# A change to a kernel

A Trainium2 kernel in raw Bass. Each change is traced through the code before it is run; then its result is given, and at the end why.

## The inputs

From the reference program:

~~~python
D_MODEL = 1024
BATCH = 1
SEQ = 1024
DEPTH = 1
DEC_BATCH = 8
DEC_SEQ = 4
PAST_LEN = 8192
PAGE_SIZE = 128
D_MIX = 2 * D_MODEL
D_SSM = D_MIX // 2
SSM_HEAD_DIM = 64
SSM_HEADS = D_SSM // SSM_HEAD_DIM
SSM_GROUPS = 2
HEADS_PER_GROUP = SSM_HEADS // SSM_GROUPS
SSM_STATE = 128
CONV_K = 4
C_CONV = D_SSM + 2 * SSM_GROUPS * SSM_STATE
SSD_CHUNK = 128
D_SG = D_MIX - D_SSM
SG_CHUNK = 128
SG_HEADS = 8
SG_HEAD_DIM = D_SG // SG_HEADS
IN_COLS = D_SSM + C_CONV + SSM_HEADS + 2 * D_SG
N_EXPERT_GROUPS = 4
EXPERTS_PER_GROUP = 8
N_EXPERTS = N_EXPERT_GROUPS * EXPERTS_PER_GROUP
TOP_K = 2
D_FF_EXPERT = D_MODEL // 2
MOE_BLOCK = 128
EPS = 1e-6
kernel_name = 'hymba_ssd_gmlp_hiermoe_step'
~~~

The reference program's inputs, by name, type and shape:

~~~text
x_prompt: float32 [1, 1024, 1024]
x_sample: float32 [8, 4, 1024]
state_conv: float32 [1, 8, 3, 1536]
state_ssm: float32 [1, 8, 2, 8, 64, 128]
norm_mix_w: float32 [1, 1024]
w_in: float32 [1, 1024, 4624]
conv_w: float32 [1, 4, 1536]
conv_b: float32 [1, 1536]
dt_bias: float32 [1, 16]
a_log: float32 [1, 16]
d_skip: float32 [1, 16]
ssm_norm_w: float32 [1, 1024]
sg_norm_w: float32 [1, 1024]
sg_w: float32 [1, 8, 128, 128]
sg_b: float32 [1, 8, 128]
w_out: float32 [1, 2048, 1024]
norm_ffn_w: float32 [1, 1024]
w_router_group: float32 [1, 1024, 4]
b_router_group: float32 [1, 4]
w_router_expert: float32 [1, 1024, 32]
b_router_expert: float32 [1, 32]
w_gate: float32 [1, 32, 1024, 512]
w_up: float32 [1, 32, 1024, 512]
w_down: float32 [1, 32, 512, 1024]
norm_final_w: float32 [1024]
~~~

## The kernel

This version passes the check below. Parts that the changes do not touch are left out, as marked.

~~~python
import math
from contextlib import ExitStack
import concourse.bass as bass
from concourse import mybir
ALU = mybir.AluOpType
ACT = mybir.ActivationFunctionType
AX = mybir.AxisListType
F32 = mybir.dt.float32
I32 = mybir.dt.int32
U32 = mybir.dt.uint32
F32R = mybir.dt.float32r
P = 128
D = 1024
KT = D // P
SEQ = 1024
DEC_B, DEC_S = 8, 4
TS = DEC_B * DEC_S
T = SEQ + TS
NT = SEQ // P
HEADS, HD, NSTATE, GROUPS = 16, 64, 128, 2
CONV_K = 4
C_CONV = D + 2 * GROUPS * NSTATE
SGH = 8
E, EG, EPG = 32, 4, 8
FF = D // 2
EPS = 1e-6
MAXBLK = -(-2 * T // P) + E
# ... lines 28 to 32 left out
CT_N = 12
N_TILES = 36
Q_Z, Q_V = 12, 20
def wait(eng, sem, value):
    if not (isinstance(value, int) and value <= 0):
        eng.wait_ge(sem, value)
def then_own(eng, ins, sem, value):
    ins.then_inc(sem, 1)
    eng.wait_ge(sem, value)
def rows_of(t):
    return TS if isinstance(t, int) and t == NT else P
def split_product(nc, acc, parts_l, parts_r, start, stop):
    (lh, ll), (rh, rl) = parts_l, parts_r
    nc.tensor.matmul(acc, lh, rh, start=start, stop=False)
    nc.tensor.matmul(acc, lh, rl, start=False, stop=False)
    return nc.tensor.matmul(acc, ll, rh, start=False, stop=stop)
# ... lines 49 to 53 left out
    def after(ins):
        done(ins)
        pool.wait_ge(C["const_made"], made[0])
    def select(t, pattern, base, mult, op=ALU.is_ge, fill=0.0):
        after(nc.gpsimd.affine_select(out=t, in_=t, compare_op=op, fill=fill, base=base, pattern=pattern,
                                      channel_multiplier=mult))
# ... lines 60 to 63 left out
    for name, step, mult, op in (("le", 1, -1, ALU.is_ge), ("lt", 1, -1, ALU.is_gt), ("gt", -1, 1, ALU.is_gt)):
# ... lines 65 to 88 left out
SMALL_AT = 152320
ARENA = 203904
TABLES_AT = 194560
PLACE_AT = SMALL_AT + 20480
GROUP = 3
def front(nc, A, S, C, bank):
    with ExitStack() as ctx:
        def sem(name):
            return ctx.enter_context(nc.semaphore(name))
        at = S["at"]
        used = [SMALL_AT]
        def own(name, shape, dt=F32):
            t = at(name, used[0], shape, dt)
            used[0] += -(-4 * math.prod(shape[1:]) // 32) * 32
            assert used[0] <= ARENA, (name, used[0])
            return t
# ... lines 105 to 145 left out
        tail = own("tail", [P, CT_N, DEC_B + 1, CONV_K - 1])
# ... lines 147 to 158 left out
        def late(name, shape):
            t = at(name, spare[0], shape)
            spare[0] += -(-4 * math.prod(shape[1:]) // 32) * 32
            assert spare[0] <= old_conv_at + 2464, name
            return t
# ... lines 164 to 182 left out
        hn = [at("hn0", SMALL_AT, [P, D]), at("hn1", SMALL_AT + 7168, [P, D])]
        junk = at("junk", SMALL_AT + 11264, [P, D])
# ... lines 185 to 198 left out
        zeroed, consts_done = sem("zeroed"), sem("consts_done")
        out_stored = sem("front_out_stored")
# ... lines 201 to 205 left out
        yo_used, yd_used, gated, y_rms, yn_ready = (sem(n) for n in ("yo_used", "yd_used", "gated", "y_rms", "yn_ready"))
# ... lines 207 to 213 left out
        late_loaded = sem("late_loaded")
# ... lines 215 to 224 left out
        tail_stored, dve_own, act_own = sem("tail_stored"), sem("dve_own"), sem("act_own")
# ... lines 226 to 240 left out
        def rows(t):
            return slice(t * P, t * P + rows_of(t))
        block = ctx.enter_context(nc.Block())
        @block.sync
        def _(sp):
            def load_w(q):
                sp.dma_start(w[q % 2][:], A["w_in_tiles"][q]).then_inc(w_loaded[q % 2], 16)
            def load_x(t):
                src = xs if t == NT else xp[rows(t), :]
# ... lines 250 to 439 left out
        def _(pe):
# ... lines 441 to 473 left out
            def turn(q):
# ... lines 475 to 479 left out
                for g in range(3):
# ... lines 481 to 486 left out
                    for s in range(4 if g < 2 else 1):
                        t = 4 * g + s
                        r = rows_of(t)
                        dst = bank[3 + g][:, s * P:(s + 1) * P] if t < NT else bank[5][0:TS, 384:512]
                        last = nc.tensor.transpose(dst, feat[j][:, t * P:t * P + r], C["ident"][:])
# ... lines 492 to 506 left out
                last = nc.tensor.transpose(bank[6][0:r, 32 * t:32 * t + 32], dt_raw[:, rows(t)], C["ident"][0:32, 0:32])
# ... lines 508 to 514 left out
            for q in range(3, Q_V):
# ... lines 516 to 529 left out
                if q == Q_Z + 3:
                    pe.wait_ge(seg_ready, 1)
                    acc = bank[6][0:TS, :].rearrange("p (h l) -> p h l", h=HEADS)
# ... lines 533 to 564 left out
                        last = nc.tensor.transpose(banks[half][:, q * P:q * P + r], y_t[0:r, k * P:(k + 1) * P], C["ident"][0:r, 0:r])
                    last.then_inc(yT_psum, 1)
            for i in range(NT):
# ... lines 568 to 577 left out
                def sums(quarters):
                    for q in quarters:
                        if q >= 2:
                            pe.wait_ge(seg_exp, 4 * i + q)
                        acc = bank[6 + q % 2][:].rearrange("p (h l) -> p h l", h=4)
                        nc.tensor.matmul(acc, gt_r[:], seg_h[:, 4 * q:4 * q + 4, :], start=True, stop=False)
                        nc.tensor.matmul(acc, gt_r[:], seg_l[:, 4 * q:4 * q + 4, :], start=False, stop=True).then_inc(seg_psum, 1)
                def diag(hd):
# ... lines 586 to 668 left out
                        last = nc.tensor.transpose(banks[half][:, q * P:q * P + r], hn[t % 2][0:r, k * P:(k + 1) * P], C["ident"][0:r, 0:r])
# ... lines 670 to 676 left out
            def counts(g):
                pe.wait_ge(assigned, g + 1)
                acc = bank[7][:, 0:E * (GROUP + 1)].rearrange("p (t e) -> p t e", e=E)
# ... lines 680 to 743 left out
                                last = nc.tensor.transpose(bank[6 + c // 4][0:TS, (c % 4) * P:(c % 4 + 1) * P], yoT_s[:, c, :], C["ident"][:])
# ... lines 745 to 773 left out
        def _(act):
            links = [0]
            S["act_own"] = act_own, links
            def after(ins):
                links[0] += 1
                then_own(act, ins, act_own, links[0])
            def norm_stats(t):
# ... lines 781 to 784 left out
                nc.scalar.activation(stat[j][0:r, 1:2], stat[j][0:r, 0:1], ACT.Sqrt, bias=C["eps"][0:r, :],
                                     scale=1.0 / D).then_inc(rms_done, 1)
# ... lines 787 to 1018 left out
        def _(dve):
            for j in range(2):
                nc.vector.memset(raw[j][:, 0:3], 0.0).then_inc(zeroed, 1)
            links = [0]
# ... lines 1023 to 1026 left out
            def after(ins):
                linked(ins)
                dve.wait_ge(dve_own, links[0])
# ... lines 1030 to 1094 left out
            def dt_begin():
                dve.wait_ge(dt_psum, NB3 + 1)
                got = bank[6][:, 0:32 * (NT + 1)].rearrange("p (t c) -> p t c", c=32)
# ... lines 1098 to 1196 left out
            for i in range(NT):
# ... lines 1198 to 1232 left out
                for g in range(GROUPS):
# ... lines 1234 to 1237 left out
                    ins = nc.vector.tensor_tensor(y[:, s], y[:, s], z[:, s], ALU.mult)
# ... lines 1239 to 1265 left out
            def finish_sg(t):
# ... lines 1267 to 1270 left out
                for q in range(2):
                    dve.wait_ge(sv_psum, 2 * t + q + 1)
                    hs = slice(4 * q, 4 * q + 4)
                    got = bank[6 + q][:].rearrange("p (h t) -> p h t", h=4)[:, :, 0:r]
                    if r == P:
                        ins = nc.vector.tensor_tensor(ysgt[:, hs, :], got, sgb[:, hs, :], ALU.add)
                    else:
                        for hh in range(4):
                            seqs = lambda s: s.rearrange("p (b s) -> p b s", s=DEC_S)
                            ins = nc.vector.tensor_tensor(seqs(ysgt[:, 4 * q + hh, 0:TS]), seqs(got[:, hh, :]),
# ... lines 1281 to 1327 left out
            def route(g):
                t0 = GROUP * g
                tiles = slice(t0, t0 + GROUP)
# ... lines 1331 to 1366 left out
            def gates(g):
                tiles = slice(GROUP * g, GROUP * (g + 1))
# ... lines 1369 to 1377 left out
                after(nc.vector.tensor_tensor(S["gate"][:, tiles, :], top, wide(r1[:, 3, :], 2), ALU.mult))
            def count(g):
                tiles = slice(GROUP * g, GROUP * (g + 1))
                dve.wait_ge(count_psum, g + 1)
                wait(dve, counted, g)
                got = bank[7][:, 0:E * (GROUP + 1)].rearrange("p (t e) -> p t e", e=E)
                after(nc.vector.tensor_tensor(S["before"][:, tiles, :], got[:, 0:GROUP, :], run[:].unsqueeze(1).to_broadcast([P, GROUP, E]), ALU.add))
                nc.vector.tensor_tensor(run[:], got[:, GROUP, :], run[:], ALU.add).then_inc(counted, 1)
            def place(g):
                tiles = slice(GROUP * g, GROUP * (g + 1))
                if g == 0:
                    dve.wait_ge(old_stored, 16 * DEC_B)
# ... lines 1390 to 1401 left out
                dve.wait_ge(dve_own, links[0])
# ... lines 1403 to 1421 left out
            for g in range(3):
                for k in range(16):
                    if g == 0:
                        if k == 0:
                            dve.wait_ge(late_loaded, 32)
# ... lines 1427 to 1464 left out
        def _(pool):
# ... lines 1466 to 1468 left out
            def store_turned(q, dst, col):
                j = 0 if q >= Q_V else q % 2
                pool.wait_ge(tr_free, 3 * turn_of(q) + 3)
                pool.dma_start(dst[0:SEQ, col:col + P].rearrange("(t p) c -> p t c", p=P), stage[j][:, 0:NT, :]).then_inc(stage_stored[j], 16)
                pool.dma_start(dst[SEQ:T, col:col + P], stage[j][0:TS, NT, :]).then_inc(stage_stored[j], 16)
            def segs(i):
                pool.wait_ge(seg_psum, 4 * i + 1)
                for seg, part in ((seg_h, dta_h), (seg_l, dta_l)):
                    ins = nc.gpsimd.tensor_tensor(seg[:], C["le"][:].unsqueeze(1).to_broadcast([P, HEADS, P]),
# ... lines 1478 to 1484 left out
            for q in range(Q_V - 1):
# ... lines 1486 to 1493 left out
                if q == Q_Z + 1:
                    pool.wait_ge(consts_done, N_CONSTS)
                    for seg, part in ((seg_hs, dta_h), (seg_ls, dta_l)):
                        ins = nc.gpsimd.tensor_tensor(seg[:], le_s[:].unsqueeze(1).to_broadcast([TS, HEADS, TS]),
# ... lines 1498 to 1512 left out
            for i in range(NT):
# ... lines 1514 to 1523 left out
                wait(pool, gated, i)
# ... lines 1525 to 1546 left out
def experts(nc, A, S, C, bank):
    with ExitStack() as ctx:
        def sb(name, shape, dt=F32):
            return ctx.enter_context(nc.sbuf_tensor(name, shape, dt))
        def sem(name):
            return ctx.enter_context(nc.semaphore(name))
        at = S["at"]
        used = [TABLES_AT]
        def own(name, shape, dt=F32):
            t = at(name, used[0], shape, dt)
            used[0] += -(-4 * math.prod(shape[1:]) // 32) * 32
            assert used[0] <= ARENA, (name, used[0])
            return t
        N_ASG = 2 * (NT + 1)
        over = own("over", [P, E, NT + 1])
        n_blk, blk_end, row0 = own("n_blk", [P, E]), own("blk_end", [P, E]), own("row0", [P, E])
# ... lines 1563 to 1573 stand in the diff
        wgu, wd, wgu_h = (S[n] for n in ("wgu", "wd", "wgu_h"))
        wgu_l = at("wgu_l", 104448, [P, KT, 2, FF], F32R)
# ... lines 1576 to 1584 stand in the diff
        src_ready, dst_ready, xg_loaded = sem("src_ready"), sem("dst_ready"), sem("xg_loaded")
        gu_split, gu_used = sem("gu_split"), sem("gu_used")
        down_high, down_split, down_used = sem("down_high"), sem("down_split"), sem("down_used")
        x_high, h_high = sem("xb_high"), sem("h_high")
        silu_done, hid_ready = sem("silu_done"), sem("hid_ready")
# ... lines 1590 to 1596 stand in the diff
            return eng.value_load(blk_i[0:1, MAXBLK:MAXBLK + 1], min_val=MINBLK - 3, max_val=MAXBLK - 3)
        @block.sync
        def _(sp):
            def expert(i):
                e = sp.value_load(blk_i[0:1, bass.ds(i, 1)], min_val=0, max_val=E - 1)
                return bass.ds(e, 1)
            def load_gate_up(i):
                e = expert(i)
                at = [held(sp, i * 4 + (p - 3)) for p in range(4)]
                for p in range(4):
                    wait(sp, gu_split, at[p])
                    sp.dma_start(wgu[:, 2 * p:2 * p + 2].rearrange("p k n f -> p (k n f)"), A["w_gate_up"][e, p].rearrange("e p f -> p (e f)")).then_inc(gate_up_loaded[p], 16)
            def load_down(i):
                e = expert(i)
                at = [held(sp, i * 4 + (p - 3)) for p in range(4)]
# ... lines 1612 to 1636 stand in the diff
                                    bounds_check=T - 1, oob_is_err=False).then_inc(xg_loaded, 16)
            m = blocks_but_three(pool)
            def gather(i):
                wait(pool, xg_loaded, i * 16)
                then_own(pool, nc.gpsimd.tensor_copy(src[:], of_row[:, 0, bass.ds(i, 1)]), src_ready, i)
                wait(pool, xT_psum, i * 2)
                pool.sem_inc(holder, 1)
                pool.indirect_dma_start(out=xg[:], out_offset=None, in_=S["hn"],
# ... lines 1645 to 1669 stand in the diff
                pe.wait_ge(xg_loaded, i * 16 + 16)
                wait(pe, xT_done, i)
                for half in range(2):
                    for q in range(4):
                        last = nc.tensor.transpose(bank[4 + half][:, q * P:(q + 1) * P], xg[:, (4 * half + q) * P:(4 * half + q + 1) * P],
                                                   C["ident"][:])
                    last.then_inc(xT_psum, 1)
            def gate_up(i):
                wait(pe, hid_ready, i)
                for k in range(KT):
                    if k % 2 == 0:
                        pe.wait_ge(gu_split, i * 4 + (k // 2 + 1))
# ... lines 1682 to 1686 left out
                    if k % 2:
                        last.then_inc(gu_used, 1)
            def turn_hid(i):
                pe.wait_ge(hid_ready, i + 1)
                for f in range(FF // P):
                    last = nc.tensor.transpose(bank[6][:, f * P:(f + 1) * P], hid[:, f * P:(f + 1) * P], C["ident"][:])
                last.then_inc(hT_psum, 1)
            def down(i, first=2, turn_hid_at=None):
                pe.wait_ge(hT_done, i + 1)
                parts = (hT_h, hT_l) if first == 2 else (last_h, last_l)
                wait(pe, y_done, i if first == 2 else 0)
                for f in range(FF // P):
                    if f == turn_hid_at:
                        turn_hid(i + 1)
                    pe.wait_ge(down_split, i * 4 + (f + 1))
# ... lines 1702 to 1704 left out
                                             start=(f == 0), stop=(f == FF // P - 1))
                    last.then_inc(down_used, 1)
            for a in range(N_ASG):
                if a % (2 * GROUP) == 0 and a < 4 * GROUP + 1:
                    pe.wait_ge(placed, 1 if a < 4 * GROUP else 2)
                r = P if a < 2 * NT else TS
# ... lines 1711 to 1717 stand in the diff
            gate_up(0)
            turn_x(1)
            turn_hid(0)
            with pe.Fori(1, m + 1) as i:
                gate_up(i)
                turn_x(i + 1)
                down(i - 1)
                turn_hid(i)
# ... lines 1726 to 1731 stand in the diff
                for p in pieces:
                    act.wait_ge(gate_up_loaded[p], i * 16 + 16)
                    wait(act, gu_used, i * 4 + (p - 3))
                    s = slice(2 * p, 2 * p + 2)
                    nc.scalar.copy(wgu_h[:, s], wgu[:, s]).then_inc(gu_high, 1)
            def high_down(i, pieces=range(4)):
                for p in pieces:
                    act.wait_ge(down_loaded[p], i * 16 + 16)
                    wait(act, down_used, i * 4 + (p - 3))
                    nc.scalar.copy(wd_h[:, p, :], wd[:, p, :]).then_inc(down_high, 1)
            def high_x(i):
                act.wait_ge(xT_psum, i * 2 + 2)
                wait(act, gu_used, i * 4)
                nc.scalar.copy(xh[:], S["banks45"][:].rearrange("p (k t) -> p k t", k=KT)).then_inc(x_high, 1)
            def silu(i):
                act.wait_ge(gu_used, i * 4 + 4)
                wait(act, hid_ready, i)
                nc.scalar.activation(act_g[:], bank[0][:, :], ACT.Silu).then_inc(silu_done, 1)
            def high_hid(i, part=hT_h):
                act.wait_ge(hT_psum, i + 1)
                wait(act, down_used, i * 4 if part is hT_h else 0)
                nc.scalar.copy(part[:], bank[6][:].rearrange("p (k t) -> p k t", k=4)).then_inc(h_high, 1)
            high_x(0)
            m = blocks_but_three(act) + 1
            def block_of(i):
                high_gate_up(i + 1, range(3))
                silu(i)
                high_x(i + 1)
                high_gate_up(i + 1, range(3, 4))
                high_down(i)
                high_hid(i)
            block_of(0)
            with act.Fori(1, m + 1) as i:
                block_of(i)
            silu(m + 1)
# ... lines 1767 to 1772 stand in the diff
            def after(ins):
                links[0] += 1
                then_own(dve, ins, chain, links[0])
            after(nc.vector.tensor_tensor(over[:], S["run"][:].unsqueeze(2).to_broadcast([P, E, NT + 1]),
                                          C["row_step"][:].unsqueeze(1).to_broadcast([P, E, NT + 1]), ALU.is_gt))
            after(nc.vector.tensor_reduce(n_blk[:], over[:], AX.X, ALU.add))
# ... lines 1779 to 1782 left out
            def blocks_of(a0, a1):
# ... lines 1784 to 1788 left out
                nc.vector.tensor_tensor(in_block[:, a0:a1, :], C["column_no"][:, 0:WIDE].unsqueeze(1).to_broadcast([P, n, WIDE]),
                                        of_block[:, a0:a1].unsqueeze(2).to_broadcast([P, n, WIDE]), ALU.is_equal).then_inc(placed, 1)
            def place_last():
# ... lines 1792 to 1796 left out
                tiles = slice(2 * GROUP, 3 * GROUP)
# ... lines 1798 to 1810 left out
            nc.vector.tensor_scalar(blk_i[:, MAXBLK:], blk_end[0:1, E - 1:E], -3.0, None, ALU.add).then_inc(table_ready, 1)
            after(nc.vector.tensor_scalar(ended[:], blk_end[0:MAXBLK, :], C["row_no"][0:MAXBLK, :], None, ALU.is_le))
            after(nc.vector.tensor_reduce(blk_col[:], ended[:], AX.X, ALU.add))
            nc.vector.tensor_scalar(blk_col[:], blk_col[:], float(E - 1), None, ALU.min).then_inc(blk_ready, 1)
            dve.wait_ge(rows_psum, 1)
            signed = of_row_f[:, 1, :]
            after(nc.vector.tensor_copy(signed, bank[0][:, 0:MAXBLK]))
            after(nc.vector.tensor_scalar(of_row_f[:, 2, :], signed, 0.0, float(4 * T), ALU.is_equal, ALU.mult))
            after(nc.vector.scalar_tensor_tensor(out=of_row_f[:, 0, :], in0=signed, scalar=-1.0, in1=signed, op0=ALU.mult, op1=ALU.max))
            after(nc.vector.scalar_tensor_tensor(out=of_row_f[:, 0, :], in0=of_row_f[:, 0, :], scalar=-1.0, in1=of_row_f[:, 2, :],
# ... lines 1821 to 1835 stand in the diff
                for p in pieces:
                    dve.wait_ge(gu_high, i * 4 + (p + 1))
                    s = slice(2 * p, 2 * p + 2)
                    nc.vector.tensor_tensor(wgu_l[:, s], wgu[:, s], wgu_h[:, s].bitcast(F32), ALU.subtract).then_inc(gu_split, 1)
            def low_x(i):
                dve.wait_ge(x_high, i + 1)
                nc.vector.tensor_tensor(xl[:], S["banks45"][:].rearrange("p (k t) -> p k t", k=KT), xh[:].bitcast(F32), ALU.subtract).then_inc(xT_done, 1)
            def low_down(i, pieces=range(4)):
                for p in pieces:
                    dve.wait_ge(down_high, i * 4 + (p + 1))
                    nc.vector.tensor_tensor(wd_l[:, p, :], wd[:, p, :], wd_h[:, p, :].bitcast(F32), ALU.subtract).then_inc(down_split, 1)
            def low_hid(i, parts=(hT_h, hT_l)):
                dve.wait_ge(h_high, i + 1)
                nc.vector.tensor_tensor(parts[1][:], bank[6][:].rearrange("p (k t) -> p k t", k=4), parts[0][:].bitcast(F32),
                                        ALU.subtract).then_inc(hT_done, 1)
# ... lines 1851 to 1854 left out
            def block_of(i, first=False):
                low_gate_up(i + 1, range(3))
                gated(i)
                low_x(i + 1)
                low_gate_up(i + 1, range(3, 4))
                low_down(i)
                if not first:
                    unload_y(i - 1)
                low_hid(i)
# ... lines 1864 to 1991 stand in the diff
        def sb(name, shape, dt=F32):
            return ctx.enter_context(nc.sbuf_tensor(name, shape, dt))
        C = {
            "ident": sb("ident", [P, P]), "eps": sb("eps", [P, 1]), "ones": sb("ones", [P, P]), "le": sb("le", [P, P]),
            "lt": sb("lt", [P, P]), "gt": sb("gt", [P, P]), "same": sb("same", [TS, TS]),
            "repeat": sb("repeat", [DEC_S, TS]),
            "expert_no": sb("expert_no", [P, E]), "row_step": sb("row_step", [P, NT + 1]),
            "row_no": sb("row_no", [P, 1]), "token_no": sb("token_no", [P, NT + 1, 2]), "column_no": sb("column_no", [P, P]),
            "const_made": ctx.enter_context(nc.semaphore("const_made")), "holder": ctx.enter_context(nc.semaphore("holder")),
# ... lines 2001 to 2003 left out
        bank = [pair[b // 2][:, 512 * (b % 2):512 * (b % 2 + 1)] for b in range(8)]
        S["banks23"], S["banks45"] = pair[1], pair[2]
        S["gate"] = sb("gate", [P, NT + 1, 2])
        S["hot"] = sb("hot", [P, NT + 1, 2, E])
        S["before"] = sb("before", [P, NT + 1, E])
# ... lines 2009 to 2012 left out
        def at(name, offset, shape, dt=F32):
            return nc.alloc_sbuf_tensor_at(name, shape, dt, offset=base + offset)
        S["at"] = at
        S["place"] = at("place", PLACE_AT, [P, 2 * (NT + 1), P], F32R)
        S["wgu"], S["wd"] = at("wgu", 0, [P, KT, 2, FF]), at("wd", 32768, [P, FF // P, D])
        S["wgu_h"] = at("wgu_h", 57344, [P, KT, 2, FF], F32R)
        for name, parts in (("gate_up_loaded", 4), ("down_loaded", 4)):
# ... lines 2020 to 2033 stand in the diff
    w = w_in[0]
    z, xbc, u, v = w[:, :COL_X], w[:, COL_X:COL_DT], w[:, COL_U:COL_U + D], w[:, COL_U + D:]
    pairs = [part[:, i * P:(i + 1) * P] for i in range(NT) for part in (v, u)]
    columns = np.concatenate([xbc, z, *pairs], axis=1)
    return {
        "x_prompt": x_prompt, "x_sample": x_sample,
# ... lines 2040 to 2054 left out
def kernel(**inputs):
# ... lines 2056 to 2060 left out
    arrays, A = {}, {}
    for name, a in laid_out(_np, **inputs).items():
        arrays[f"in_{name}"] = _np.ascontiguousarray(a)
        A[name] = nc.dram_tensor(f"in_{name}", a.shape, _mybir.dt.from_np(a.dtype), kind="ExternalInput").ap()
    for name, shape in OUTPUTS.items():
        A[name] = nc.dram_tensor(f"out_{name}", shape, F32, kind="ExternalOutput").ap()
    S = {name: nc.dram_tensor(f"scratch_{name}", shape, F32, kind='Internal').ap() for name, shape in SCRATCH.items()}
    program(nc, A, S)
    r = _run(nc, [arrays], core_ids=[0])
# ... lines 2070 to 2076 stand in the diff
~~~

## The check

Each version is built for the chip and then run in the instruction-level simulator with its race detector on. The run must end, and the outputs must be finite and agree with the reference within bounds. A version can fail by a data race, a semaphore race, a deadlock, NaN or inf, wrong values, a read of memory that it has not written, or a refusal by the build. The simulator fills memory that was never written with NaN and refuses most reads of bytes that still belong to an earlier tile.

## Change 1, to the kernel above

~~~diff
--- before.py
+++ after.py
@@ -1563,11 +1563,21 @@
         ended = own("ended", [MAXBLK, E])
         blk_col = own("blk_col", [MAXBLK, 1])
         blk_i = own("blk_i", [1, MAXBLK + 1], I32)
+        of_expert_at = used[0]
         of_expert, of_block = own("of_expert", [P, N_ASG, E]), own("of_block", [P, N_ASG])
         in_block = own("in_block", [P, N_ASG, WIDE], F32R)
         of_row_f = own("of_row_f", [P, 3, MAXBLK])
-        of_row = own("of_row", [P, 2, MAXBLK], I32)
+        of_row = own("of_row", [P, 3, MAXBLK], I32)
         src, dst = own("src", [P, 1], I32), own("dst", [P, 1], I32)
+        end_at = [of_expert_at]
+        def late(name, shape, dt=F32):
+            t = at(name, end_at[0], shape, dt)
+            end_at[0] += -(-4 * math.prod(shape[1:]) // 32) * 32
+            assert end_at[0] <= of_expert_at + 4 * N_ASG * E, name
+            return t
+        in_last, out_row_f = late("in_last", [P, NT + 1, 2]), late("out_row_f", [P, NT + 1])
+        out_row, late_row = late("out_row", [P, NT + 1], I32), late("late_row", [P, 2, 2], I32)
+        late_gate, st = late("late_gate", [P, 2, 2]), late("st_f", [P, NT + 3, 4])
         act_g, hid, xg = at("act_g", 49152, [P, FF]), at("hid", 51200, [P, FF]), at("xg", 53248, [P, D])
         xh, xl = at("xh_blk", 92160, [P, KT, P], F32R), at("xl_blk", 96256, [P, KT, P], F32R)
         yb = at("yb", 100352, [P, D])
@@ -1576,9 +1586,18 @@
         wd_h, wd_l = at("wd_h", 137216, [P, FF // P, D], F32R), at("wd_l", 153600, [P, FF // P, D], F32R)
         hT_h, hT_l = at("hT_h", 169984, [P, FF // P, P], F32R), at("hT_l", 172032, [P, FF // P, P], F32R)
         last_h, last_l = at("last_h", 92160, [P, FF // P, P], F32R), at("last_l", 96256, [P, FF // P, P], F32R)
+        w_final, h_first = at("w_final", 190464, [P, D]), at("h_first", 174080, [P, FIRST, D])
+        h_rest = at("h_rest", 0, [P, NT + 1 - FIRST, D])
+        yy = [at(f"yy{t}", o, [P, 2, D]) for t, o in enumerate((20480, 57344, 104448, 65536, 112640, 73728, 120832, 81920, 129024))]
+        junk = at("junkf", 169984, [P, D])
+        diag = [at("diag0", 90112, [P, 2, 2, P]), at("diag1", 49152, [P, 2, 2, P])]
+        h = [h_first[:, t, :] if t < FIRST else h_rest[:, t - FIRST, :] for t in range(NT + 1)]
+        h += [wgu[:, KT - 1].rearrange("p n f -> p (n f)"), xg[:]]
+        yy = [y[:] for y in yy] + [wd[:, 0:2, :], wd[:, 2:4, :]]
+        gate = [S["gate"][:, t, :] for t in range(NT + 1)] + [late_gate[:, j, :] for j in range(2)]
         table_ready = sem("table_ready")
         chain, begun = S["dve_own"]
-        blk_ready, blk_psum = sem("blk_ready"), sem("blk_psum")
+        blk_ready = sem("blk_ready")
         placed = sem("placed")
         zeroed, rows_psum, rows_ready = sem("zeroed"), sem("rows_psum"), sem("rows_ready")
         gate_up_loaded, down_loaded, gu_high = S["gate_up_loaded"], S["down_loaded"], S["gu_high"]
@@ -1590,7 +1609,21 @@
         xT_psum, xT_done = sem("xTb_psum"), sem("xTb_done")
         hT_psum, hT_done = sem("hT_psum"), sem("hT_done")
         y_done, y_stored = sem("y_done"), sem("y_stored")
+        loaded = [sem(f"final_loaded{t}") for t in range(NT)]
+        loaded, loaded_at = loaded + [loaded[1]], [48 + 32, 64, 32, 32, 32, 32, 32, 32, 64]
+        late_loaded, out_stored = sem("late_loaded"), sem("out_stored")
+        summed, rms, out_ready = (sem(n) for n in ("summed", "rms", "out_ready"))
+        diag_ready, pe_summed = sem("diag_ready"), sem("pe_summed")
         holder = C["holder"]
+        def live(t):
+            return TS if t == NT else P
+        def psum_of(t, half):
+            return bank[(0, 6, 2, 4)[ON_PE.index(t)] + half][:, :]
+        def is_loaded(eng, t):
+            if t <= NT:
+                eng.wait_ge(loaded[t], loaded_at[t])
+            else:
+                eng.wait_ge(late_loaded, 16 * (5 if t == NT + 1 else 8))
         block = ctx.enter_context(nc.Block())
         def blocks_but_three(eng):
             eng.wait_ge(table_ready, 2)
@@ -1612,25 +1645,41 @@
                 for p in range(4):
                     wait(sp, down_split, at[p])
                     sp.dma_start(wd[:, p, :], A["w_down"][e, p * P:(p + 1) * P, :].rearrange("e p d -> p (e d)")).then_inc(down_loaded[p], 16)
+            for t in range(2):
+                rows, n = ((slice(0, SEQ), P), (slice(SEQ, T), TS))[t]
+                tiles = slice(0, NT) if t == 0 else slice(NT, NT + 1)
+                sp.dma_start(S["gates"][rows, :].rearrange("(t p) k -> p t k", p=n), S["gate"][0:n, tiles, :]).then_inc(loaded[0], 16)
             m = blocks_but_three(sp) + 1
             load_gate_up(1)
+            sp.wait_ge(rows_ready, 1)
+            sp.dma_start(w_final[:], A["norm_final_w"][0].partition_broadcast(P)).then_inc(loaded[0], 16)
+            for t in range(FIRST):
+                sp.dma_start(h[t], S["h"][t * P:t * P + P, :]).then_inc(loaded[t], 16)
             with sp.Fori(0, m) as i:
                 load_gate_up(i + 2)
                 load_down(i + 1)
+            def load_h(t):
+                sp.dma_start(h[t][0:live(t), :], S["h"][t * P:t * P + live(t), :]).then_inc(loaded[t], 16)
+            sp.wait_ge(gu_split, m * 4 + 8)
+            sp.sem_inc(holder, 1)
+            load_h(NT)
+            load_h(4)
             load_down(m + 1)
-            sp.dma_start(S["w_final"][:], A["norm_final_w"][0].partition_broadcast(P)).then_inc(S["final_loaded"][0], 16)
-            sp.wait_ge(rows_ready, 1)
-            for j in range(FIRST):
-                sp.dma_start(S["h_final"][:, j, :], S["h"][j * P:(j + 1) * P, :]).then_inc(S["final_loaded"][j], 16)
-            sp.wait_ge(gu_split, m * 4 + 8)
-            for t in range(FIRST, NT + 1):
-                sp.dma_start(S["h_late"][0:rows_of(t), t - FIRST, :], S["h"][t * P:t * P + rows_of(t), :]).then_inc(S["final_loaded"][t], 16)
+            for t in (5, 6, 7):
+                load_h(t)
+            picked = S["picked"].rearrange("(k t) d -> t k d", k=2)
             sp.wait_ge(y_stored, m * 16 + 32)
-            sp.sem_inc(holder, 1)
+            for t in (8, 1, 0, 2, 3, 4, 5, 6, 7):
+                used = 0 if t == 0 else (t + 1) // 2
+                if used:
+                    sp.wait_ge(gu_used, m * 4 + (4 + used))
+                sp.sem_inc(holder, 1)
+                sp.dma_start(yy[t][0:live(t)], picked[t * P:t * P + live(t)]).then_inc(loaded[t], 16)
         @block.gpsimd
         def _(pool):
             nc.gpsimd.memset(xg[:], 0.0).then_inc(zeroed, 1)
-            pool.wait_ge(zeroed, 1)
+            nc.gpsimd.memset(yb[:], 0.0).then_inc(zeroed, 1)
+            pool.wait_ge(zeroed, 2)
             pool.wait_ge(rows_ready, 1)
             pool.indirect_dma_start(out=xg[:], out_offset=None, in_=S["hn"],
                                     in_offset=bass.IndirectOffsetOnAxis(ap=of_row[:, 0, 0:1], axis=0),
@@ -1645,25 +1694,75 @@
                                         in_offset=bass.IndirectOffsetOnAxis(ap=src[:], axis=0),
                                         bounds_check=T - 1, oob_is_err=False).then_inc(xg_loaded, 16)
             def scatter(i):
-                wait(pool, y_stored, i * 16)
-                then_own(pool, nc.gpsimd.tensor_copy(dst[:], of_row[:, 1, bass.ds(i, 1)]), dst_ready, i + 1)
+                pool.wait_ge(y_stored, i * 16 + 32)
+                pool.sem_inc(holder, 1)
+                then_own(pool, nc.gpsimd.tensor_copy(dst[:], of_row[:, 1, bass.ds(i, 1)]), dst_ready, i + 3)
                 pool.wait_ge(y_done, i + 1)
                 pool.sem_inc(holder, 1)
                 pool.indirect_dma_start(out=S["picked"], out_offset=bass.IndirectOffsetOnAxis(ap=dst[:], axis=0),
                                         in_=yb[:], in_offset=None, bounds_check=2 * T - 1, oob_is_err=False).then_inc(y_stored, 16)
             gather(1)
+            for j in range(2):
+                if j:
+                    pool.wait_ge(y_stored, 16)
+                then_own(pool, nc.gpsimd.tensor_copy(dst[:], of_row[:, 1, bass.ds(m + (1 + j), 1)]), dst_ready, j + 1)
+                pool.indirect_dma_start(out=S["picked"], out_offset=bass.IndirectOffsetOnAxis(ap=dst[:], axis=0),
+                                        in_=yb[:], in_offset=None, bounds_check=2 * T - 1, oob_is_err=False).then_inc(y_stored, 16)
             gather(2)
             with pool.Fori(1, m + 1) as i:
                 gather(i + 2)
                 scatter(i - 1)
             scatter(m)
+            last = m + 2
+            pool.wait_ge(rows_ready, 2)
+            then_own(pool, nc.gpsimd.memset(late_gate[:], 0.0), zeroed, 3)
+            for j in range(2):
+                nc.gpsimd.tensor_copy(late_row[:, j, 0:1], of_row[:, 0, bass.ds(m + (1 + j), 1)]).then_inc(zeroed, 1)
+                nc.gpsimd.tensor_copy(late_row[:, j, 1:2], of_row[:, 2, bass.ds(m + (1 + j), 1)]).then_inc(zeroed, 1)
+            pool.wait_ge(zeroed, 7)
+            is_loaded(pool, 0)
+            def late_gather(j, out, table, k=0):
+                pool.indirect_dma_start(out=out, out_offset=None, in_=table,
+                                        in_offset=bass.IndirectOffsetOnAxis(ap=late_row[:, j, k:k + 1], axis=0),
+                                        bounds_check=(2 * T if k else T) - 1, oob_is_err=False).then_inc(late_loaded, 16)
+            def store(n):
+                t = ORDER[n]
+                r = live(t)
+                rows = out_row[0:r, t:t + 1] if t <= NT else late_row[:, t - NT - 1, 0:1]
+                pool.wait_ge(out_ready, n + 2)
+                pool.indirect_dma_start(out=A["y"], out_offset=bass.IndirectOffsetOnAxis(ap=rows, axis=0), in_=h[t][0:r, :],
+                                        in_offset=None, bounds_check=T - 1, oob_is_err=False).then_inc(out_stored, 16)
+            pool.wait_ge(gu_split, m * 4 + 12)
+            pool.sem_inc(holder, 1)
+            late_gather(0, h[NT + 1], S["h"])
+            for j in range(2):
+                late_gather(j, late_gate[:, j, :], S["gates"])
+            for n in range(STORED_FIRST):
+                store(n)
+            for t in range(NT + 1):
+                is_loaded(pool, t)
             scatter(m + 1)
-            last = m + 2
-            then_own(pool, nc.gpsimd.tensor_copy(src[:], of_row[:, 1, bass.ds(last, 1)]), dst_ready, last + 1)
+            then_own(pool, nc.gpsimd.tensor_copy(src[:], of_row[:, 1, bass.ds(last, 1)]), dst_ready, last + 3)
+            pool.wait_ge(y_stored, m * 16 + 64)
             pool.wait_ge(y_done, last + 1)
             pool.sem_inc(holder, 1)
             pool.indirect_dma_start(out=S["picked"], out_offset=bass.IndirectOffsetOnAxis(ap=src[:], axis=0),
                                     in_=xg[:], in_offset=None, bounds_check=2 * T - 1, oob_is_err=False).then_inc(y_stored, 16)
+            for n in range(STORED_FIRST, STORED_FIRST + 2):
+                store(n)
+            pool.wait_ge(down_split, m * 4 + 12)
+            pool.wait_ge(y_stored, m * 16 + 80)
+            pool.sem_inc(holder, 1)
+            for k in range(2):
+                late_gather(0, yy[NT + 1][:, k, :], S["picked"], k)
+            late_gather(1, h[NT + 2], S["h"])
+            for k in range(2):
+                late_gather(1, yy[NT + 2][:, k, :], S["picked"], k)
+            for n in range(STORED_FIRST + 2, NT + 2):
+                store(n)
+            pool.wait_ge(out_stored, 16 * (NT + 2))
+            store(NT + 2)
+            pool.wait_ge(out_stored, 16 * (NT + 3))
         @block.tensor
         def _(pe):
             def turn_x(i):
@@ -1711,7 +1810,7 @@
                 last = nc.tensor.matmul(bank[0][:, 0:WIDE], S["place"][0:r, a, :], in_block[0:r, a, :], start=(a == 0), stop=(a == N_ASG - 1))
             last.then_inc(rows_psum, 1)
             pe.wait_ge(blk_ready, 1)
-            nc.tensor.matmul(bank[1][0:1, 0:MAXBLK], blk_col[:], C["ident"][0:MAXBLK, 0:MAXBLK], start=True, stop=True).then_inc(blk_psum, 1)
+            nc.tensor.matmul(bank[1][0:1, 0:MAXBLK], blk_col[:], C["ident"][0:MAXBLK, 0:MAXBLK], start=True, stop=True).then_inc(rows_psum, 1)
             pe.wait_ge(rows_ready, 1)
             m = blocks_but_three(pe) + 1
             turn_x(0)
@@ -1726,6 +1825,19 @@
             gate_up(m + 1)
             down(m, turn_hid_at=2)
             down(m + 1, first=4)
+            for n, t in enumerate(ON_PE):
+                is_loaded(pe, t)
+                if n == 0:
+                    pe.wait_ge(diag_ready, 8)
+                    pe.wait_ge(hT_done, m + 2)
+                if n >= 2:
+                    pe.wait_ge(y_done, m + (n - 1))
+                for half in range(2):
+                    s = slice(half * 512, (half + 1) * 512)
+                    acc = psum_of(t, half)
+                    nc.tensor.matmul(acc, C["ident"][:], h[t][:, s], start=True, stop=False)
+                    nc.tensor.matmul(acc, diag[n // 2][:, n % 2, 0, :], yy[t][:, 0, s], start=False, stop=False)
+                    nc.tensor.matmul(acc, diag[n // 2][:, n % 2, 1, :], yy[t][:, 1, s], start=False, stop=True).then_inc(pe_summed, 1)
         @block.scalar
         def _(act):
             def high_gate_up(i, pieces):
@@ -1767,6 +1879,25 @@
             high_down(m + 1, range(2))
             high_hid(m + 1, last_h)
             high_down(m + 1, range(2, 4))
+            act_own, links = S["act_own"]
+            def after(ins):
+                links[0] += 1
+                then_own(act, ins, act_own, links[0])
+            act.wait_ge(down_used, m * 4 + 4)
+            act.sem_inc(holder, 1)
+            for t in ORDER:
+                r = live(t)
+                if t in ON_PE:
+                    for half in range(2):
+                        act.wait_ge(pe_summed, 2 * ON_PE.index(t) + half + 1)
+                        after(nc.scalar.activation(junk[:, half * 512:(half + 1) * 512], psum_of(t, half), ACT.Square,
+                                                   accum_out=st[:, t, 2 * half:2 * half + 1]))
+                    after(nc.scalar.activation(st[:, t, 2:3], st[:, t, 2:3], ACT.Identity, bias=C["eps"][:], scale=1.0 / D))
+                    nc.scalar.activation(st[:, t, 1:2], st[:, t, 0:1], ACT.Sqrt, bias=st[:, t, 2:3], scale=1.0 / D).then_inc(rms, 1)
+                else:
+                    act.wait_ge(summed, ON_DVE.index(t) + 1)
+                    after(nc.scalar.activation(junk[0:r, :], h[t][0:r, :], ACT.Square, accum_out=st[0:r, t, 0:1]))
+                    nc.scalar.activation(st[0:r, t, 1:2], st[0:r, t, 0:1], ACT.Sqrt, bias=C["eps"][0:r, :], scale=1.0 / D).then_inc(rms, 1)
         @block.vector
         def _(dve):
             links = begun
@@ -1821,15 +1952,16 @@
                                                  op0=ALU.add, op1=ALU.add))
             after(nc.vector.tensor_scalar(of_row_f[:, 2, :], signed, 0.0, float(T), ALU.is_lt, ALU.mult))
             after(nc.vector.tensor_tensor(of_row_f[:, 1, :], of_row_f[:, 0, :], of_row_f[:, 2, :], ALU.add))
-            nc.vector.tensor_copy(of_row[:], of_row_f[:, 0:2, :]).then_inc(rows_ready, 1)
-            dve.wait_ge(blk_psum, 1)
+            nc.vector.tensor_copy(of_row[:, 0:2, :], of_row_f[:, 0:2, :]).then_inc(rows_ready, 1)
+            dve.wait_ge(rows_psum, 2)
             nc.vector.tensor_copy(blk_i[:, 0:MAXBLK], bank[1][0:1, 0:MAXBLK]).then_inc(table_ready, 1)
+            nc.vector.tensor_scalar(of_row[:, 2, :], of_row_f[:, 0, :], float(T), None, ALU.add).then_inc(rows_ready, 1)
             def gated(i):
                 dve.wait_ge(silu_done, i + 1)
                 wait(dve, hT_psum, i)
                 nc.vector.tensor_tensor(hid[:], act_g[:], bank[1][:, :], ALU.mult).then_inc(hid_ready, 1)
             def unload_y(i):
-                wait(dve, y_stored, i * 16)
+                dve.wait_ge(y_stored, i * 16 + 32)
                 dve.wait_ge(down_used, i * 4 + 4)
                 nc.vector.tensor_copy(yb[:], S["banks23"][:]).then_inc(y_done, 1)
             def low_gate_up(i, pieces):
@@ -1864,128 +1996,79 @@
             block_of(0, first=True)
             with dve.Fori(1, m + 1) as i:
                 block_of(i)
-            gated(m + 1)
-            low_down(m + 1, range(2))
-            low_hid(m + 1, (last_h, last_l))
-            unload_y(m)
-            low_down(m + 1, range(2, 4))
-            dve.wait_ge(down_used, (m + 1) * 4 + 4)
-            nc.vector.tensor_copy(xg[:], S["banks45"][:]).then_inc(y_done, 1)
-FIRST = 4
-ON_PE = [1, 3, 5, 7]
-ORDER = [8, 0, 1, 2, 3, 4, 5, 6, 7]
-def combine(nc, A, S, C, bank):
-    with ExitStack() as ctx:
-        def sb(name, shape, dt=F32):
-            return ctx.enter_context(nc.sbuf_tensor(name, shape, dt))
-        def sem(name):
-            return ctx.enter_context(nc.semaphore(name))
-        at = S["at"]
-        yy = [at(f"yy{t}", 49152 + 8192 * t, [P, 2, D]) for t in range(NT + 1)]
-        h = [S["h_final"][:, t, :] if t < FIRST else S["h_late"][:, t - FIRST, :] for t in range(NT + 1)]
-        w = S["w_final"]
-        junk = at("junkf", 122880, [P, D])
-        st = at("st_f", 126976, [P, NT + 1, 4])
-        diag = at("diag", 20480, [P, len(ON_PE), 2, P])
-        loaded, loaded_at = S["final_loaded"], [48, 64, 32, 32, 32, 32, 32, 32, 64]
-        out_stored = sem("out_stored")
-        summed, rms, out_ready = (sem(n) for n in ("summed", "rms", "out_ready"))
-        diag_ready, pe_summed = sem("diag_ready"), sem("pe_summed")
-        on_dve = [t for t in ORDER if t not in ON_PE]
-        block = ctx.enter_context(nc.Block())
-        @block.sync
-        def _(sp):
-            for t in (8, 1, 0, 3, 2, 5, 4, 7, 6):
-                r = rows_of(t)
-                sp.dma_start(yy[t][0:r], S["picked"].rearrange("(k t) d -> t k d", k=2)[t * P:t * P + r]).then_inc(loaded[t], 16)
-        @block.gpsimd
-        def _(pool):
-            for n, t in enumerate(ORDER):
-                r = rows_of(t)
-                pool.wait_ge(out_ready, n + 1)
-                dst = A["y_sample"] if r == TS else A["y_prompt"][t * P:t * P + r, :]
-                pool.dma_start(dst, h[t][0:r, :]).then_inc(out_stored, 16)
-            pool.wait_ge(out_stored, 16 * (NT + 1))
-        def psum_of(t, half):
-            return bank[2 * (ON_PE.index(t) % 4) + half]
-        @block.tensor
-        def _(pe):
-            pe.wait_ge(diag_ready, 2 * len(ON_PE))
-            for n, t in enumerate(ON_PE):
-                pe.wait_ge(loaded[t], loaded_at[t])
-                for half in range(2):
-                    s = slice(half * 512, (half + 1) * 512)
-                    acc = psum_of(t, half)[:, :]
-                    nc.tensor.matmul(acc, C["ident"][:], h[t][:, s], start=True, stop=False)
-                    nc.tensor.matmul(acc, diag[:, n, 0, :], yy[t][:, 0, s], start=False, stop=False)
-                    nc.tensor.matmul(acc, diag[:, n, 1, :], yy[t][:, 1, s], start=False, stop=True).then_inc(pe_summed, 1)
-        @block.scalar
-        def _(act):
-            act_own, links = S["act_own"]
-            def after(ins):
-                links[0] += 1
-                then_own(act, ins, act_own, links[0])
-            for t in ORDER:
-                r = rows_of(t)
-                if t in ON_PE:
-                    for half in range(2):
-                        act.wait_ge(pe_summed, 2 * ON_PE.index(t) + half + 1)
-                        after(nc.scalar.activation(junk[:, half * 512:(half + 1) * 512], psum_of(t, half)[:, :], ACT.Square,
-                                                   accum_out=st[:, t, 2 * half:2 * half + 1]))
-                    after(nc.scalar.activation(st[:, t, 2:3], st[:, t, 2:3], ACT.Identity, bias=C["eps"][:], scale=1.0 / D))
-                    nc.scalar.activation(st[:, t, 1:2], st[:, t, 0:1], ACT.Sqrt, bias=st[:, t, 2:3], scale=1.0 / D).then_inc(rms, 1)
-                else:
-                    act.wait_ge(summed, on_dve.index(t) + 1)
-                    after(nc.scalar.activation(junk[0:r, :], h[t][0:r, :], ACT.Square, accum_out=st[0:r, t, 0:1]))
-                    nc.scalar.activation(st[0:r, t, 1:2], st[0:r, t, 0:1], ACT.Sqrt, bias=C["eps"][0:r, :], scale=1.0 / D).then_inc(rms, 1)
-        @block.vector
-        def _(dve):
-            dve_own, links = S["dve_own"]
-            def after(ins):
-                links[0] += 1
-                then_own(dve, ins, dve_own, links[0])
+            def make_diag(n):
+                for k in range(2):
+                    nc.vector.tensor_scalar(diag[n // 2][:, n % 2, k, :], C["ident"][:], gate[ON_PE[n]][:, k:k + 1], None, ALU.mult).then_inc(diag_ready, 1)
             def add(t):
-                r = rows_of(t)
-                dve.wait_ge(loaded[t], loaded_at[t])
+                r = live(t)
+                is_loaded(dve, t)
                 for k in range(2):
-                    ins = nc.vector.scalar_tensor_tensor(out=h[t][0:r, :], in0=yy[t][0:r, k, :], scalar=S["gate"][0:r, t, k:k + 1],
+                    ins = nc.vector.scalar_tensor_tensor(out=h[t][0:r, :], in0=yy[t][0:r, k, :], scalar=gate[t][0:r, k:k + 1],
                                                          in1=h[t][0:r, :], op0=ALU.mult, op1=ALU.add)
                     if k == 0:
                         after(ins)
                     else:
                         ins.then_inc(summed, 1)
             def norm(t):
-                r = rows_of(t)
+                r = live(t)
                 dve.wait_ge(rms, ORDER.index(t) + 1)
                 after(nc.vector.reciprocal(st[0:r, t, 3:4], st[0:r, t, 1:2]))
                 if t in ON_PE:
                     for half in range(2):
                         s = slice(half * 512, (half + 1) * 512)
-                        ins = nc.vector.scalar_tensor_tensor(out=h[t][:, s], in0=psum_of(t, half)[:, :], scalar=st[:, t, 3:4], in1=w[:, s],
+                        ins = nc.vector.scalar_tensor_tensor(out=h[t][:, s], in0=psum_of(t, half), scalar=st[:, t, 3:4], in1=w_final[:, s],
                                                              op0=ALU.mult, op1=ALU.mult)
                 else:
-                    ins = nc.vector.scalar_tensor_tensor(out=h[t][0:r, :], in0=h[t][0:r, :], scalar=st[0:r, t, 3:4], in1=w[0:r, :],
+                    ins = nc.vector.scalar_tensor_tensor(out=h[t][0:r, :], in0=h[t][0:r, :], scalar=st[0:r, t, 3:4], in1=w_final[0:r, :],
                                                          op0=ALU.mult, op1=ALU.mult)
                 ins.then_inc(out_ready, 1)
-            for n, t in enumerate(ON_PE):
-                for k in range(2):
-                    nc.vector.tensor_scalar(diag[:, n, k, :], C["ident"][:], S["gate"][:, t, k:k + 1], None, ALU.mult).then_inc(diag_ready, 1)
+            flat_last = in_last[:].rearrange("p t k -> p (t k)")
+            after(nc.vector.tensor_scalar(flat_last, of_block[:], 2.0, blk_end[:, E - 1:E], ALU.add, ALU.is_ge))
+            after(nc.vector.tensor_reduce(out_row_f[:], in_last[:], AX.X, ALU.max))
+            after(nc.vector.tensor_scalar(out_row_f[:], out_row_f[:], float(4 * T), -1.0, ALU.mult, ALU.add))
+            nc.vector.tensor_tensor(out_row[:], out_row_f[:], C["token_no"][:, :, 0], ALU.add).then_inc(out_ready, 1)
+            make_diag(0)
+            make_diag(1)
+            gated(m + 1)
+            low_down(m + 1, range(2))
+            low_hid(m + 1, (last_h, last_l))
+            dve.wait_ge(hid_ready, m + 2)
+            make_diag(2)
+            make_diag(3)
+            unload_y(m)
+            low_down(m + 1, range(2, 4))
             add(NT)
+            dve.wait_ge(down_used, (m + 1) * 4 + 4)
+            nc.vector.tensor_copy(xg[:], S["banks45"][:]).then_inc(y_done, 1)
+            add(1)
+            norm(NT)
             add(0)
-            norm(NT)
-            for t in range(2, NT, 2):
-                add(t)
-                norm(t - 2)
-                norm(t - 1)
-            norm(NT - 2)
-            norm(NT - 1)
+            norm(1)
+            norm(0)
+            add(3)
+            norm(2)
+            norm(3)
+            add(5)
+            norm(4)
+            norm(5)
+            norm(6)
+            add(9)
+            norm(7)
+            norm(9)
+            add(10)
+            norm(10)
+FIRST = 4
+ON_PE = [2, 4, 6, 7]
+ON_DVE = [8, 1, 0, 3, 5, 9, 10]
+ORDER = [8, 1, 0, 2, 3, 4, 5, 6, 7, 9, 10]
+STORED_FIRST = 2
 OUTPUTS = {
-    "y_prompt": (SEQ, D), "y_sample": (TS, D), "conv_tail": (P, CT_N, DEC_B + 1, CONV_K - 1),
+    "y": (T, D), "conv_tail": (P, CT_N, DEC_B + 1, CONV_K - 1),
     "ssm_prompt": (NSTATE, D), "ssm_sample": (DEC_B, NSTATE, D), "sg_v_sample": (TS, D),
 }
 SCRATCH = {
     "z": (T, D), "xb": (T, D + GROUPS * NSTATE), "bct": (2 * GROUPS * NSTATE, T), "uT": (D, T), "v": (T, D), "yT": (D, T),
-    "h": (T, D), "hn": (T, D), "picked": (2 * T, D),
+    "h": (T, D), "hn": (T, D), "picked": (2 * T, D), "gates": (T, 2),
 }
 def program(nc, A, S):
     with ExitStack() as ctx:
@@ -2020,14 +2103,7 @@
             S[name] = [ctx.enter_context(nc.semaphore(f"{name}{p}")) for p in range(parts)]
         S["gu_high"] = ctx.enter_context(nc.semaphore("gu_high"))
         front(nc, A, S, C, bank)
-        S["w_final"] = at("w_final", 190464, [P, D])
-        S["h_final"] = at("h_final", 174080, [P, FIRST, D])
-        S["h_late"] = at("h_late", 0, [P, NT + 1 - FIRST, D])
-        late = [ctx.enter_context(nc.semaphore(f"f_loaded{t}")) for t in (4, 5, 7, 6)]
-        first = [ctx.enter_context(nc.semaphore(f"final_loaded{j}")) for j in range(FIRST)]
-        S["final_loaded"] = first + [late[0], late[1], late[3], late[2], first[1]]
         experts(nc, A, S, C, bank)
-        combine(nc, A, S, C, bank)
 def laid_out(np, x_prompt, x_sample, state_conv, state_ssm, norm_mix_w, w_in, conv_w, conv_b, dt_bias, a_log, d_skip,
              ssm_norm_w, sg_norm_w, sg_w, sg_b, w_out, norm_ffn_w, w_router_group, b_router_group, w_router_expert,
              b_router_expert, w_gate, w_up, w_down, norm_final_w):
@@ -2070,7 +2146,7 @@
     got = {name: r.results[0][f"out_{name}"] for name in OUTPUTS}
     tail = got["conv_tail"].transpose(2, 3, 1, 0).reshape(1, DEC_B + 1, CONV_K - 1, C_CONV)
     state = (GROUPS, HEADS // GROUPS, HD, NSTATE)
-    return (got["y_prompt"].reshape(1, SEQ, D), got["y_sample"].reshape(DEC_B, DEC_S, D), tail[:, 0:1],
+    return (got["y"][0:SEQ].reshape(1, SEQ, D), got["y"][SEQ:].reshape(DEC_B, DEC_S, D), tail[:, 0:1],
             got["ssm_prompt"].T.reshape(1, 1, *state), tail[:, 1:],
             got["ssm_sample"].transpose(0, 2, 1).reshape(1, DEC_B, *state),
             got["sg_v_sample"].reshape(1, DEC_B, DEC_S, D))
~~~

### Trace

1. Hunks in order.
 - Tables: `of_row` grows to three planes. `in_last`, `out_row_f`, `out_row`, `late_row`, `late_gate` and `st` overlay `of_expert`.
 - Arena: `w_final`, `h_first`, `h_rest`, `yy`, `junk` and `diag` move into the experts block. Tiles 9 and 10 use `wgu`, `xg` and `wd`.
 - Semaphores: `loaded`, `late_loaded`, `summed`, `rms`, `out_ready`, `diag_ready`, `pe_summed`. `blk_psum` folds into `rows_psum`.
 - SP: gates are stored, `w_final` and `h` load early, and `picked` is read before the last two blocks are scattered.
 - Pool: zero scatters, late gathers and indexed stores.
 - PE, ACT, DVE: combine work at the tail; `combine` is removed.
 - Outputs merge into `y`; scratch `gates` is added.

2. Table space. MAXBLK is 17+32 = 49. In bytes: over 1152, three block tables 384, ended 128, blk_col 32, blk_i 224, of_expert 2304, of_block 96, of_row_f 608, of_row 608, src/dst 64, which is 5600. The limit is 203904-194560 = 9344, leaving 3744 for `in_block`, so WIDE may be 52. WIDE's definition is left out; 49 to 52 fit. The overlay takes 96+64+64+32+32+192 = 480 of 2304.

3. Block counts. Let B be the `blocks_but_three` value, with blocks 0..B+2. Pool uses m=B; SP, PE and ACT add 1. SP's `y_stored` wait is 16(B+1)+32 = 16B+48: two zero scatters plus scatters 0..B. Blocks B+1 and B+2 are not yet stored; their tokens are redone as tiles 9 and 10. `of_block+2 >= blk_end` marks exactly those, and 4T sends the normal store out of bounds.

4. Does scatter(B+1) overwrite `picked` while SP still reads it? Pool runs `is_loaded(pool, t)` for t=0..8 first. Tile 0 counts gates 32, `w_final` 16, h 16, yy 16 = 80. Tiles 1 and 8 share four DMAs, 64, and both wait for the whole 64. Closed.

5. `dst` and `yb`. The zero scatters set `dst_ready` 1 and 2, scatter(0) 3, scatter(B+1) B+4, the last B+5. Each scatter waits for all earlier stores, i*16+32, before changing `dst`. `unload_y(0)` waits 32, so `yb` stays zero until both zero scatters land.

6. Overlays. yy1 at 57344 and yy2 at 104448 are pair 0 of `wgu_h` and `wgu_l`, and need gu_used 4m+5; yy3/yy4 pair 1, yy5/yy6 pair 2, yy7/yy8 pair 3 match `(t+1)//2`. yy0 and `h_rest` lie in `wgu` after gu_split 4m+8, which is the final total. h[9] is 28672..32768, after yy0. diag1 lies on `act_g`, written after hid_ready m+2; diag0 sits in the gap 90112..92160. `junk` covers hT_h/hT_l, and ACT waits down_used 4m+4, covering down(B+1); down(B+2) uses `last_h`/`last_l`. `h_first` overlaps `place`, whose PE reads precede rows_ready.

7. PSUM. Tile 2 takes banks 0/1 and tile 4 banks 6/7 after hT_done m+2; tile 6 takes 2/3 after y_done m+1; tile 7 takes 4/5 after y_done m+2. These counts cover the copies out of those banks.

8. Can moving `load_down(m+1)` behind gu_split deadlock? The last gu_split comes in block_of(B+1) ahead of low_down(B+1), whose load was issued in the SP loop at i=B. No cycle. DVE's add order 8,1,0,3,5,9,10 equals ON_DVE, and norms follow ORDER; out_ready starts at 1, so `n + 2` fits.

9. Who orders `w_final`? Its DMA increments only `loaded[0]`. The old DVE order was `add(0)` and then `norm(NT)`, and add(0) waited for that semaphore. The new order is `add(NT)`, the xg copy, `add(1)`, `norm(NT)`, `add(0)`. norm(NT) reads `w_final[0:r, :]`. Before it DVE waits loaded[1]>=64 for tiles 8 and 1, down_used, `dve_own` and rms>=1. None is raised by the `w_final` DMA.

10. Is there an indirect path? rms 1 comes from ACT after summed 1, which is add(NT); ACT waits on no `loaded[t]`. PE observes `loaded` only for 2, 4, 6, 7. Pool does wait loaded[0]>=80, but its next signal that DVE consumes is late_loaded, in add(9). Its store(0) itself waits out_ready 2, produced by norm(NT). SP never waits loaded[0]. No wait on the `w_final` load's own semaphore reaches DVE before `norm(NT)`.

11. Could issue order replace it? h1 is issued later on the same SP queue, but the Trainium skill's DMA page says completion is not FIFO per issuing engine. Its strongly ordered semaphore writes do give per-engine order. `w_final` and h1 both span 128 partitions, so both use 16 engines, and all 64 counts of loaded[1] would physically follow `w_final`. On silicon the value is then likely right. The program, though, expresses no wait on that DMA's completion, and whether the detector credits the per-engine order is not shown.

12. `late_loaded`. Tile 9 waits 80: h9, two gates, two yy9. Pool then issues h10 and two yy10 on the same semaphore with no wait between, total 128. Can h10's increments fill the 80? The same skill page warns that two DMAs in flight sharing one semaphore can satisfy an intermediate count early: one engine may post extra while another still owes yy9. So add(9) may start with yy9 incomplete. `out_stored`, by contrast, is waited only at full totals, 16*10 and 16*11.

13. Late data. `late_gate` is zeroed and `late_row` copied before zeroed 7; out-of-range rows leave finite old data. A token in both late tiles is stored twice with the same value, the second after out_stored 160. These close.

14. Two completion gaps remain. `norm(NT)` reading `w_final` is reached first and lacks its wait on every schedule; the `late_loaded` intermediate wait comes later and would be a semaphore race. The forecast is a data race on `w_final` between the SP load and DVE's norm of tile 8. The main doubt is a detector that orders DMAs of one queue, which would excuse both.

Verdict before the run: it fails with a data race (chance of passing: 37 in 100).

### Result

The version failed with a semaphore race.

~~~text
SemaphoreRace: DVE (I-10391) waits for semaphore $249 late_loaded >= 80, which can be met by Pool (I-9345) (incremented it to 16), Pool (I-9348) (incremented it to 32), Pool (I-9351) (incremented it to 48), Pool (I-9411) (incremented it to 64), Pool (I-9414) (incremented it to 80) and also by Pool (I-9345) (incremented it to 16), Pool (I-9348) (incremented it to 32), Pool (I-9351) (incremented it to 48), Pool (I-9420) (incremented it to 112), Pool (I-9423) (incremented it to 128): on hardware the wait may pass after either.
~~~

## Trying a fix

Step 12 found this: DVE's `late_loaded` >= 80 is tile 9's wait in `add(9)`; 64 and 80 are its `yy` gathers, 112 and 128 are tile 10's. Pool must wait for 80 first. Steps 9 to 11's missing `w_final` wait is mended too.

~~~diff
--- before.py
+++ after.py
@@ -1756,4 +1756,5 @@
             for k in range(2):
                 late_gather(0, yy[NT + 1][:, k, :], S["picked"], k)
+            pool.wait_ge(late_loaded, 80)
             late_gather(1, h[NT + 2], S["h"])
             for k in range(2):
@@ -2042,4 +2043,5 @@
             nc.vector.tensor_copy(xg[:], S["banks45"][:]).then_inc(y_done, 1)
             add(1)
+            is_loaded(dve, 0)
             norm(NT)
             add(0)
~~~

With Pool waiting for 80 before tile 10's three gathers, their increments are ordered after those that DVE counts. Tile 10 still waits for the full 128. DVE's wait for `loaded[0]` >= 80 covers `w_final`, and no load it counts depends on `norm(NT)`, so neither wait closes a cycle. No space or semaphore is added. The remaining risk is a later fault, in an overlay or the indexed stores, hidden by the stop. Chance of passing: 77 in 100.

The patched version passed the check.

The pass confirms that no `late_loaded` race remains. It does not test the hunks apart, and the patched version was not run on a chip. Pool's wait cures the fault, but tile 10's three gathers no longer overlap tile 9's. DVE's wait for `loaded[0]` >= 80 puts `w_final` before `norm(NT)`, but holds `norm(NT)` for `yy[0]` too. Pool's wait is not the only mend: a DVE wait for the full 128 in `add(9)` would leave no increment uncounted, and tile 10's gathers do not depend on `add(9)`.

## Why change 1 failed

A wait for at least a count is safe when every increment it does not count is ordered after the wait, or after the increments it does count. The `yy` gathers of tile 10 were neither: Pool issued them with no wait on those of tile 9, and the message shows them filling the 80 in their place. The Trainium skill's DMA page gives the hazard. A chip could be harmed: `add(9)` could read `yy` rows before they land. Before the change tiles 9 and 10 did not exist, and `combine` waited for each `loaded[t]` at its total.

The trace in hindsight. Step 12 traced the reported fault, with the right 80 and 128 and the right page, and step 14 then ranked it second. The misjudgement is in step 14, which took the missing wait that steps 9 and 10 had found and put `norm(NT)` reading `w_final[0:r, :]` first as a data race "on every schedule". The failing run reported no race there, though DVE reaches that read before `add(9)`. Step 11 had already supplied the argument against certainty: the load of tile 1's h is issued later on SP's queue, both likely use the same 16 engines, and strongly ordered increments land after each engine's earlier writes. `add(1)` waits for all 64 of `loaded[1]` before `norm(NT)`. Which order the detector credits there is still not shown. Step 12 needed no such doubt: an intermediate count with unordered later increments is a semaphore race.

To carry over. When a change puts several DMAs on one semaphore, compare each wait with the final total: a wait below it is safe only if every later increment is ordered after the wait or after the increments it counts. Rank such a gap above one that per-engine DMA order may already cover.
